# A change to a kernel

A Trainium2 kernel in raw Bass. Each change is traced through the code before it is run; then its result is given, and at the end why.

## The inputs

From the reference program:

~~~python
D_MODEL = 1024
BATCH = 1
SEQ = 512
DEPTH = 2
HEAD_DIM = 64
ROT_DIM = HEAD_DIM // 4
ROPE_THETA = 500000.0
NORM_EPS = 1e-6
Q_BLOCK = 128
D_FF = 2816
SB_HEADS = 4
NSA_HEADS = 8
NSA_GROUPS = 2
NSA_HPG = NSA_HEADS // NSA_GROUPS
NSA_CMP_LEN = 32
NSA_CMP_STRIDE = 16
NSA_CMP_HIDDEN = 2 * HEAD_DIM
NSA_SEL_LEN = 64
NSA_SEL_N = 16
NSA_WINDOW = 512
NSA_FORCED_SCORE = 1.0e4
DSA_HEADS = 4
DSA_IDX_HEADS = 8
DSA_IDX_DIM = 32
DSA_IDX_ROT = DSA_IDX_DIM // 4
DSA_TOPK = 256
SB_W = SB_HEADS * HEAD_DIM
NSA_QW = NSA_HEADS * HEAD_DIM
NSA_KVW = NSA_GROUPS * HEAD_DIM
DSA_QW = DSA_HEADS * HEAD_DIM
IN_WIDTHS = (SB_W, SB_W, SB_W,
             NSA_QW, NSA_KVW, NSA_KVW, NSA_KVW, NSA_KVW, NSA_KVW, NSA_KVW, 3 * NSA_HEADS,
             DSA_QW, HEAD_DIM, HEAD_DIM, DSA_IDX_HEADS * DSA_IDX_DIM, DSA_IDX_DIM, DSA_IDX_HEADS)
D_IN = sum(IN_WIDTHS)
DEPTH_2 = 1
HEADS_PER_GROUP = 8
DILATED_GROUPS = ((128, 1), (512, 4), (2048, 16))
N_GROUPS = len(DILATED_GROUPS)
def setup_inputs(seed=0):
    out = dict(first_inputs(seed))
    for name, value in second_inputs(seed + 1).items():
        if name != "x":
            out[name + "_2"] = value
    return out
def setup_inputs(seed=0):
    import zlib
    import numpy as np
    out = dict(_drawn_inputs(seed))
    spreads = {}
    factors = {'ffn1_norm': 2.922,
     'nsa_q_norm': 8.0,
     'nsa_k_norm': 8.0,
     'dsa_q_norm': 8.0,
     'dsa_k_norm': 8.0,
     'ffn2_norm': 4.012,
     'b_glu_2': 24.033,
     'b_conv_ln_2': 24.805,
     'rel_bias_table_2': 8.0,
     'g_pre_mix_2': 8.0,
     'b_dw_2': 31.689,
     'g_conv_ln_2': 8.0,
     'b_conv_out_2': 37.349,
     'g_post_mix_2': 8.0,
     'g_pre_ffn_2': 7.27,
     'g_post_ffn_2': 8.0}
    for name, (base, spread) in spreads.items():
        noise = np.random.default_rng([zlib.crc32(name.encode()), seed]).standard_normal(out[name].shape)
        drawn = base * np.exp(spread * noise) if base else spread * noise
        out[name] = jnp.asarray(drawn.astype(out[name].dtype))
    for name, factor in factors.items():
        out[name] = (out[name] * factor).astype(out[name].dtype)
    return out
~~~

## The kernel

This version passes the check below. Parts that the changes do not touch are left out, as marked.

~~~python
import math
import itertools
from contextlib import ExitStack
import numpy as np
import concourse.bass as bass
from concourse import mybir
P = 128
F32 = mybir.dt.float32
F32R = mybir.dt.float32r
ALU = mybir.AluOpType
ACT = mybir.ActivationFunctionType
AX = mybir.AxisListType
D, S, L = 1024, 512, 2
KD = D // P
TB = S // P
# ... lines 16 to 20 left out
UNIT = 8 * P
# ... lines 22 to 25 left out
HD, G, SB_H = 64, 2, 4
STRIDE, NC = 16, 32
# ... lines 28 to 32 left out
CU = S + CW - 1
BW = 640
B2_WIDTHS = dict(b_value=KD, b_gate=KD, b_dw=KD, w_dw=KD * CW, g_ln=KD, b_ln=KD, b_conv_out=KD, g_post_mix=KD, g_post_ffn=KD)
B2 = {n: (sum(list(B2_WIDTHS.values())[:i]), w) for i, (n, w) in enumerate(B2_WIDTHS.items())}
B2_COLS = sum(B2_WIDTHS.values())
SBUF_END = 229344
class Place:
    def __init__(self, nc, start):
        self.nc, self.at, self.most = nc, start, start
    def tensor(self, name, cols, dtype=F32):
        t = self.nc.alloc_sbuf_tensor_at(name, [P, cols], dtype, offset=self.at)
        self.at += -(-cols * 4 // 32) * 32
        assert self.at <= 229368, (name, self.at)
        return t
def program(nc, A, out, layers=L, dumps=()):
    n_units = A["units"].shape[0]
    fixed = Place(nc, 16512)
    x_at = fixed.at
    x = fixed.tensor("x", KD * S)
    h_hi_at = fixed.at
    h_hi = fixed.tensor("h_hi", KD * S, F32R)
    h_lo = fixed.tensor("h_lo", KD * S, F32R)
    raw = [fixed.tensor(f"unit_raw{s}", UNIT) for s in range(SLOTS)]
    w_hi, w_lo = [], []
    for i in range(SLOTS):
        if i == GATE_SLOTS:
            w_idle_at = fixed.at
        w_hi.append(fixed.tensor(f"unit_hi{i}", UNIT, F32R))
        w_lo.append(fixed.tensor(f"unit_lo{i}", UNIT, F32R))
    cst = fixed.tensor("constants", A["constants"].shape[1])
# ... lines 63 to 68 stand in the diff
    ssq = fixed.tensor("ssq", S)
    diag = val[0]
    ident, ones = cst[:, 0:P], cst[:, P:2 * P]
    inv_d_sq = cst[:, 2 * P:3 * P]
    inv_d = inv_d_sq[:, 0:1]
    arena = fixed.at
# ... lines 75 to 83 left out
    part3 = Place(nc, mix.at)
    mix.at += 64
    o_hi = part3.tensor("o_hi", KD * S, F32R)
    o_lo = part3.tensor("o_lo", KD * S, F32R)
    m_hi = part3.tensor("m_hi", KD * S, F32R)
    m_lo = part3.tensor("m_lo", KD * S, F32R)
    mc_at = mix.at
    mc = mix.tensor("mixer_constants", A["mixer_constants"].shape[1])
    heads_at = mix.at
    heads_t = mix.tensor("heads_t", 12 * S)
    v_nat = mix.tensor("v_nat", TB * 512)
    small = mix.tensor("small", TB * SMALL)
    sb_t = mix.tensor("sb_t", 4 * S)
    kc_at = mix.at
# ... lines 98 to 102 left out
    before = Place(nc, o_t_at)
    xc = [(part1 if q % 2 else before).tensor(f"xc{q}", 4 * XW[q % 2], F32R) for q in range(4)]
    assert before.at <= o_t_at + KD * S * 4 + 64
    zn = [part1.tensor(f"zn{i}", 512) for i in range(TB)]
# ... lines 107 to 109 left out
    hid = [part1.tensor(f"hid{i}", NC if i < 2 else P) for i in range(4)]
# ... lines 111 to 115 left out
    def xc_moved(q, g, rows, first):
        return xc[q][rows, :].bitcast(F32).rearrange("p (n g w) -> p n g w", n=2, g=G)[:, :, g, first:first + S]
    def xc_blocks(q, part, i):
        at = STRIDE * (q % 2) + 2 * i + 1
# ... lines 120 to 130 stand in the diff
    kc_lo = nc.alloc_sbuf_tensor_at("kc_lo", [P, NC], F32R, offset=kc_at)
    picked, mask_k = idle.tensor("picked", S), idle.tensor("mask_k", S)
    spread_c = [idle.tensor(f"spread_c{i}", S) for i in range(2)]
# ... lines 134 to 144 stand in the diff
    sig_c = [part3.tensor(f"sig_c{i}", S) for i in range(3)]
    part = [silu_tile for silu_tile in (part3.tensor(f"part{i}", S) for i in range(2))]
    norm_heads = (8, 8, 2)
    def w2(kv):
# ... lines 149 to 154 left out
    tri, mask_c, mask_strict, mask_cmp = const(P), const(S), const(P), const(TB * NC)
# ... lines 156 to 159 left out
    one_col = ones[:, 0:1]
    y = nc.alloc_sbuf_tensor_at("y", [P, KD * S], F32, offset=h_hi_at)
    b2 = nc.alloc_sbuf_tensor_at("block2_columns", [P, B2_COLS], F32, offset=SBUF_END - B2_COLS * 4)
# ... lines 163 to 170 left out
    ya = nc.alloc_sbuf_tensor_at("ya", [P, KD * S], F32, offset=merge.at)
# ... lines 172 to 175 left out
    o_lo2 = nc.alloc_sbuf_tensor_at("o_lo2", [P, 4 * S], F32R, offset=merge.at)
    sig2 = [merge.tensor(f"sig2_{i}", 2 * S) for i in range(3)]
    sig2.append(nc.alloc_sbuf_tensor_at("sig2_3", [P, 2 * S], F32, offset=sq_at))
# ... lines 179 to 187 left out
    neg_s2 = [neg_s2, nc.alloc_sbuf_tensor_at("neg_s2_1", [P, 1280], F32, offset=sq_at)] + [over_x.tensor(f"neg_s2_{i}", 1280) for i in (2, 3)]
# ... lines 189 to 194 left out
    y_mix = nc.alloc_sbuf_tensor_at("y_mix", [P, KD * S], F32, offset=c_hi_at)
# ... lines 196 to 203 left out
    bank = [nc.alloc_psum_tensor(f"bank{i}", [P, S], F32) for i in range(8)]
# ... lines 205 to 212 left out
    gate_sent = sem("gate_sent")
    stored, x_final, x_final_pool = sem("stored"), sem("x_final"), sem("x_final_pool")
    bias_made, bias_stored = sem("bias_made"), sem("bias_stored")
    bias_in = [sem(f"bias_in{i}") for i in range(2)]
# ... lines 217 to 223 stand in the diff
        s[n] = sem(n)
    nums = [v.num for v in s.values()]
    assert nums == list(range(nums[0], nums[0] + len(nums)))
    phase_sems = range(nums[0], nums[-1] + 1)
# ... lines 228 to 239 left out
    def split_hi(act, r, u):
# ... lines 241 to 243 left out
        nc.scalar.activation(w_hi[u % SLOTS][:], raw[u % SLOTS][:], ACT.Copy).then_inc(unit_hi, 1)
    def split_lo(dve, r, u):
        dve.wait_ge(unit_hi, SLOTS * r + u + 1)
        nc.vector.tensor_tensor(w_lo[u % SLOTS][:], raw[u % SLOTS][:], w_hi[u % SLOTS][:].bitcast(F32),
                                ALU.subtract).then_inc(unit_lo, 1)
    MIX1_UNITS, MIX1_EMPTY = 28, (26, 27)
    def first_gate_hi(act, r):
# ... lines 251 to 255 left out
        nc.scalar.activation(w_hi[u % SLOTS][:], raw[u % SLOTS][:], ACT.Copy).then_inc(unit_hi, 1 + len(MIX1_EMPTY))
    def first_gate_lo(dve, r):
        u = MIX1_UNITS
        dve.wait_ge(unit_hi, SLOTS * r + u + 1)
        nc.vector.tensor_tensor(w_lo[u % SLOTS][:], raw[u % SLOTS][:], w_hi[u % SLOTS][:].bitcast(F32),
                                ALU.subtract).then_inc(unit_lo, 1 + len(MIX1_EMPTY))
    def three(out_ap, w_h, w_l, r_h, r_l, first, last):
        nc.tensor.matmul(out_ap, w_h, r_h, start=first, stop=False)
        nc.tensor.matmul(out_ap, w_h, r_l, start=False, stop=False)
        return nc.tensor.matmul(out_ap, w_l, r_h, start=False, stop=last)
    def unit_product(pe, r, u, dst, hi, lo, k0=0, n=8, first=True, last=True, late=None, each=None):
# ... lines 267 to 277 left out
    def unit_part(pe, r, u, dst, first, end, arrive=False):
# ... lines 279 to 299 left out
    def tile_sum_pe(pe, k, no, dst, done, squares=None):
# ... lines 301 to 306 left out
    def spread_pe(pe, use):
        pe.wait_ge(s["stat_diag"], TB * (use + 1))
        nc.tensor.matmul(bank[6][:], ones, diag[:], start=True, stop=True).then_inc(s["rstd"], 1)
# ... lines 310 to 323 left out
    def scaled_hi(act, xk, hk, gain):
        nc.scalar.activation(hk, xk, ACT.Copy, scale=gain).then_inc(s["h_hi"], 1)
    def scaled_lo(dve, xk, hk, lk, gain, no):
        dve.wait_ge(s["h_hi"], no)
        nc.vector.scalar_tensor_tensor(out=lk, in0=xk, scalar=gain, in1=hk.bitcast(F32), op0=ALU.mult,
                                       op1=ALU.subtract).then_inc(s["h_lo"], 1)
# ... lines 330 to 379 left out
    def ffn_act(act, f, r, g=None, last=False):
        fence(act, f)
        stats_act(act, 0, eps_col[:, 0:1])
        with act.Fori(0, FT // 2) as i:
            for t in range(2):
# ... lines 385 to 389 left out
                nc.scalar.activation(act_hi[:, bass.ds(2 * i * S + t * S, S)], val[t][:], ACT.Copy).then_inc(s["act_hi"], 1)
# ... lines 391 to 406 left out
    def ffn_dve(dve, f, r, g=None, last=False):
# ... lines 408 to 414 left out
        with dve.Fori(0, FT // 2) as i:
            for t in range(2):
# ... lines 417 to 430 left out
                nc.vector.tensor_tensor(act_lo[:, a], val[t][:], act_hi[:, a].bitcast(F32),
                                        ALU.subtract).then_inc(s["act_lo"], 1)
        rd = r + FT // 2
        def down(i, final=False):
            for t in range(4):
# ... lines 436 to 440 left out
                if last:
                    ins = nc.vector.tensor_copy(y[:, a], bank[4 + t % 2][:])
                else:
                    ins = nc.vector.scalar_tensor_tensor(out=x[:, a], in0=bank[4 + t % 2][:], scalar=0.5, in1=x[:, a],
# ... lines 445 to 465 left out
    VALUE_BANKS, KV_BANKS, TURN_BANKS = [3, 4, 5, 6], (2, 1), (7, 0, 7, 0)
    def chunk_banks(c):
        return NAT_BANKS[c % 2] if c < 3 else VALUE_BANKS
    def natural_unit(pe, r, u, banks, k0, nk, cols, first, last, read=None, made=None, arrive=False, used=1, between=None):
# ... lines 470 to 512 left out
        unit_part(pe, r, 1, bank[1], 0, SPREAD_AT, arrive=True)
# ... lines 514 to 547 left out
        nc.tensor.transpose(bank[KV_BANKS[0]][:, 0:NC], kcn[0:NC, 0:P], ident[0:NC, 0:NC]).then_inc(s["cmp_turned"], 1)
        pe.wait_ge(s["t_out"], 3 * TB)
        gate_products(pe, r + 7, 0, 0, 24)
    def compress(pe, r, u, i):
        q = (u - 17) // 2
        if q == 0 and i == 0:
            pe.wait_ge(s["xc_in"], 16 * 8)
            pe.wait_ge(s["t_out"], TB + 1)
        if i == 0:
            pe.wait_ge(unit_lo, SLOTS * r + u + 1)
        dst = bank[KV_BANKS[q // 2]][:, 0:G * NC].rearrange("p (g c) -> p g c", g=G)
# ... lines 559 to 561 left out
    def mix1_act(act, f, r, l):
        fence(act, f)
        act.dma_start(mc[:], A["mixer_constants"]).then_inc(s["mixer_in"], 16)
        act.dma_start(gn[:], A["mixer_gains"][l]).then_inc(s["mixer_in"], 16)
        act.dma_start(x_kept, x[:]).then_inc(s["x_sent"], 16)
# ... lines 567 to 573 left out
        act.wait_ge(s["mixer_in"], 32)
        for u in range(MIX1_UNITS):
            def out_t(c, b):
                act.wait_ge(s["turned"], 4 * c + b + 1)
                src = bank[turn_bank(c, b)][:, 0:512].rearrange("p (j t) -> p j t", j=4)
                dst = heads_t[:, 4 * c * S:4 * (c + 1) * S].rearrange("p (j t) -> p j t", j=4)[:, :, b * P:(b + 1) * P]
                for lo, hi, scale in {0: ((0, 4, QS),), 1: ((0, 2, 1.0), (2, 4, QS)), 2: ((0, 4, 1.0),)}[c]:
                    a = nc.scalar.activation(dst[:, lo:hi, :], src[:, lo:hi, :], ACT.Copy, scale=scale)
                a.then_inc(s["t_out"], 1)
# ... lines 583 to 593 left out
            if u in (1, 2, 3, 4):
                q = u - 1
                act.wait_ge(s["x_val"], q + 1)
                act.wait_ge(s["pad"], 1)
                for g in range(G):
                    a = nc.scalar.activation(xc_made(q, 0, g), val[q % 2][64 * g:64 * g + 64, :], ACT.Copy)
                a.then_inc(s["x_hi"], 1)
            if u in (3, 4, 5, 6):
                q = u - 3
                act.wait_ge(s["x_hi"], q + 1)
                act.wait_ge(s["x_lo"], q + 1)
                act.dma_start(xc_moved(q, 0, slice(64, 128), 0), xc_moved(q, 0, slice(0, 64), 1)).then_inc(s["xc_in"], 16)
                act.dma_start(xc_moved(q, 1, slice(0, 64), 1), xc_moved(q, 1, slice(64, 128), 0)).then_inc(s["xc_in"], 16)
            if u in ends:
                if u == 9:
                    act.wait_ge(s["stat_rs"], 1)
                for b in range(TB):
# ... lines 611 to 613 left out
                    if c == 1 or c == 2:
                        act.wait_ge(s["turned"], 4 * (c - 1) + b + 1)
                    if c < 2:
                        nc.scalar.activation(zn[b][:], z[:], ACT.Copy, scale=rstd).then_inc(s["zn"], 1)
                    elif c == 2:
                        nc.scalar.activation(zn[b][:, 0:384], z[:, 0:384], ACT.Copy, scale=rstd)
                        nc.scalar.activation(small[:, b * SMALL:(b + 1) * SMALL], z[:, 416:512], ACT.Copy, scale=rstd)
                        nc.scalar.activation(zn[b][:, 384:512].rearrange("p (n d) -> p n d", n=4),
                                             z[:, 384:416].unsqueeze(1).to_broadcast([P, 4, IDX_D]), ACT.Copy, scale=rstd).then_inc(s["zn"], 1)
                    else:
                        nc.scalar.activation(v_nat[:, b * 512:(b + 1) * 512], z[:], ACT.Copy, scale=rstd)
            for c in range(3):
                for b, at in enumerate((10, 10, 11, 11) if c < 2 else (10, 10, 10, 10)):
                    if u == at + 4 * c:
                        n = norm_heads[c]
                        act.wait_ge(s["head_sum"], 4 * c + b + 1)
                        nc.scalar.activation(hstd[:, b * 8:b * 8 + n], hss[:, b * 8:b * 8 + n], ACT.Sqrt,
                                             bias=eps_col[:, 0:1], scale=1.0 / HD).then_inc(s["head_std"], 1)
            if u in (20, 23):
                kv = 0 if u == 20 else 1
                act.wait_ge(unit_used, SLOTS * r + (19 if kv == 0 else 23) + 1 + 1)
                for g in range(G):
                    n = 1 if kv == 0 else 4
                    nc.scalar.activation(hid[2 * kv + g][:, 0:n * NC].rearrange("p (n c) -> p n c", n=n),
                                         bank[KV_BANKS[kv]][:, g * NC:(g + 1) * NC].unsqueeze(1).to_broadcast([P, n, NC]), ACT.Silu).then_inc(s["hid"], 1)
            if u == 20:
                act.wait_ge(s["zn"], 12)
                sm = small[:].rearrange("p (b c) -> p b c", b=TB)
                nc.scalar.activation(sm[:, :, GATE:GATE + 24], sm[:, :, GATE:GATE + 24], ACT.Sigmoid).then_inc(s["gates"], 1)
            if u == 21:
                act.wait_ge(s["cmp_keys"], 1)
                nc.scalar.activation(kcn[0:NC, 0:P], bank[KV_BANKS[0]][0:NC, 128:256], ACT.Copy).then_inc(s["zn"], 1)
            if u == 24:
                act.wait_ge(s["head_sum"], 13)
                nc.scalar.activation(hstd[0:NC, 0:2], hss[0:NC, 0:2], ACT.Sqrt, bias=eps_col[0:NC, 0:1],
                                     scale=1.0 / HD).then_inc(s["head_std"], 1)
        act.wait_ge(s["vcb_zero"], 1)
        act.wait_ge(s["cmp_mm"], 1)
# ... lines 652 to 654 left out
        act.wait_ge(s["cmp_turned"], 1)
# ... lines 656 to 658 left out
        act.wait_ge(s["x_sent"], 16)
    def mix1_dve(dve, f, r):
        fence(dve, f)
        steps = [0]
        def link(ins):
            steps[0] += 1
            ins.then_inc(s["dve_step"], 1)
            dve.wait_ge(s["dve_step"], steps[0])
# ... lines 667 to 669 left out
        def squares(q, z, rows, n):
            dve.wait_ge(s["zn"], q + 1)
            if q > 0:
                dve.wait_ge(s["head_sum"], q)
                dve.wait_ge(s["roped"], q // 4 * 4)
            link(nc.vector.tensor_tensor(zsq[rows, 0:n * HD], z[rows, 0:n * HD], z[rows, 0:n * HD], ALU.mult))
            b = q % 4 if q < 12 else 0
            nc.vector.tensor_reduce(hss[rows, b * 8:b * 8 + n], zsq[rows, 0:n * HD].rearrange("p (h d) -> p h d", d=HD),
                                    AX.X, ALU.add).then_inc(s["head_sum"], 1)
# ... lines 679 to 689 left out
        def normalise(q, z, rows, n, gain, cos, sin):
            b = q % 4 if q < 12 else 0
            p = rows.stop
            dve.wait_ge(s["head_std"], q + 1)
# ... lines 694 to 699 left out
        for u in range(MIX1_UNITS):
# ... lines 701 to 704 left out
            if u in (1, 2, 3, 4):
                q = u - 1
                if q == 0:
                    dve.wait_ge(s["mixer_in"], 32)
                    for t in xc[1::2]:
                        z = nc.vector.memset(t[:].bitcast(F32).rearrange("p (n w) -> p n w", w=XW[1])[:, :, S:XW[1]], 0.0)
                    z.then_inc(s["pad"], 1)
                if q >= 2:
                    dve.wait_ge(s["x_lo"], q - 1)
                dve.wait_ge(unit_used, SLOTS * r + 2 + 1)
                link(nc.vector.tensor_tensor(val[q % 2][:], bank[q // 2][:], rs_full[:], ALU.mult))
                nc.vector.tensor_tensor(val[q % 2][:].rearrange("p (c l) -> p c l", l=STRIDE),
                                        val[q % 2][:].rearrange("p (c l) -> p c l", l=STRIDE),
                                        pe_t(q).unsqueeze(1).to_broadcast([P, S // STRIDE, STRIDE]), ALU.add).then_inc(s["x_val"], 1)
                dve.wait_ge(s["x_hi"], q + 1)
                for g in range(G):
                    z = nc.vector.tensor_tensor(xc_made(q, 1, g), val[q % 2][64 * g:64 * g + 64, :], xc_made(q, 0, g).bitcast(F32), ALU.subtract)
                z.then_inc(s["x_lo"], 1)
            if 2 <= u < 6:
                dve.wait_ge(unit_used, SLOTS * r + u + 1 + 1)
                nc.vector.scalar_tensor_tensor(out=sb_t[:, (u - 2) * S:(u - 1) * S], in0=bank[u][:], scalar=QS if u < 4 else 1.0,
                                               in1=rs_full[:], op0=ALU.mult, op1=ALU.mult).then_inc(s["sb_out"], 1)
            if u == 18:
                for b in range(TB):
                    squares(8 + b, zn[b], every, norm_heads[2])
            for c in range(3):
                for pair, at in enumerate((10, 11) if c < 2 else (12, 13)):
# ... lines 732 to 735 left out
                    if c < 2:
                        for b in blocks:
                            squares(4 * c + b, zn[b], every, n)
                    for b in blocks:
                        last = normalise(4 * c + b, zn[b], every, n, gn[:, c * 512:c * 512 + n * HD],
                                         cos16[:, b * 16:(b + 1) * 16], sin16[:, b * 16:(b + 1) * 16])
                        if c == 2:
                            link(last)
                            last = rope(zn[b][:, 128:512], every, 12, IDX_D, 4, cos8[:, b * 8:(b + 1) * 8], sin8[:, b * 8:(b + 1) * 8])
                        last.then_inc(s["roped"], 1)
            if u == 6:
                nc.vector.memset(vc_blk[:], 0.0).then_inc(s["vcb_zero"], 1)
            if u == 22:
                rows = slice(0, NC)
                squares(12, kcn, rows, 2)
                normalise(12, kcn, rows, 2, gn[0:NC, 1152:1280], cos_c[0:NC, :], sin_c[0:NC, :]).then_inc(s["roped"], 1)
        dve.wait_ge(s["gates"], 1)
# ... lines 753 to 755 left out
    SLOTS2 = JOBS * TB
    ORDER = (0, 2, 1, 3)
    QK_ORDER = (4, 0, 1, 2, 3, 5, 6, 7, 8)
# ... lines 759 to 765 stand in the diff
        if bt < 4:
            c = ORDER[j % 4]
            t, key = 2 * (bt % 2) + c % 2, 4 + bt // 2
# ... lines 769 to 796 left out
    def ring_uses(q):
        b, at = divmod(q, JOBS)
# ... lines 799 to 802 left out
        if b < TB and at == CMP_TURN:
            uses += [("turned", b, 0)]
# ... lines 805 to 809 left out
    ring_no = {use: k for k, use in enumerate(use for q in range(SLOT_END + 1) for use in ring_uses(q))}
    def ring_bank(use):
        return bank[2 + ring_no[use] % 3]
    def group_no(b, k):
# ... lines 814 to 824 stand in the diff
        if n:
            e, i = divmod(at, 24)
            assert i + n <= 24
            gate_pieces[q] = (e, i, i + n)
# ... lines 829 to 839 left out
    def gate_hi(act, r, e):
        act.wait_ge(raw_full[e % SLOTS], 16 * (r + e // SLOTS + 1))
        act.wait_ge(unit_used, SLOTS * r + e)
        nc.scalar.activation(w_hi[e % GATE_SLOTS][:], raw[e % SLOTS][:], ACT.Copy).then_inc(unit_hi, 1)
    def gate_lo(dve, r, e):
        dve.wait_ge(unit_hi, SLOTS * r + e + 1)
        nc.vector.tensor_tensor(w_lo[e % GATE_SLOTS][:], raw[e % SLOTS][:], w_hi[e % GATE_SLOTS][:].bitcast(F32),
                                ALU.subtract).then_inc(unit_lo, 1)
    def gate_copy(act, r, e, sent):
        act.wait_ge(unit_used, SLOTS * r + e + 2)
        act.wait_ge(gate_sent, sent + 16 * e)
        nc.scalar.activation(gate_z[:], bank[7][:], ACT.Copy).then_inc(s["gate_z"], 1)
# ... lines 852 to 855 left out
    def mix2_pe(pe, f, r):
# ... lines 857 to 875 left out
        def turn(n, kb):
            pe.wait_ge(s["job_exp"], 4 * n + 4)
            dst = ring(("turn", n, kb))
# ... lines 879 to 881 left out
        def values(n, kb):
# ... lines 883 to 888 left out
            dst = o_bank_of(b, bt // 2)
# ... lines 890 to 899 left out
        def spread_weights(b, k):
            pe.wait_ge(s["coef"], group_no(b, k) + 1)
            dst = ring(("spread", b, k))
            for i in range(4 if k < 2 else 2):
                for h in range(2):
                    m = place(b, 2 * k + i // 2, i % 2 + 2 * h) if k < 2 else place(b, 4, 2 * i + h)
                    mm = nc.tensor.matmul(dst[64 * h:64 * h + 64, i * P:(i + 1) * P], coef[:, m:m + 1].to_broadcast([P, HD]), ident,
# ... lines 907 to 912 left out
        def compressed(b):
            if b == 0:
                pe.wait_ge(s["split_lo"], 10)
            dst = [ring(("compressed", b, g)) for g in range(G)]
            for h in range(4):
                query = slice(h * S + b * P, h * S + (b + 1) * P)
                for p, (q, k) in enumerate(((qk_hi, kc_hi), (qk_hi, kc_lo), (qk_lo, kc_hi))):
                    for g in range(G):
                        half = slice(64 * g, 64 * g + 64)
                        mm = nc.tensor.matmul(dst[g][:, h * NC:(h + 1) * NC], q[half, query], k[half, :], start=(p == 0), stop=(p == 2))
            mm.then_inc(s["ring_in"], 2)
        def compressed_turn(b):
            pe.wait_ge(s["cmp_scaled"], b + 1)
            dst = ring(("turned", b, 0))
            for g in range(G):
                mm = nc.tensor.transpose(dst[:, g * P:(g + 1) * P], cmp_p[:, g * P:(g + 1) * P], ident)
            mm.then_inc(s["ring_in"], 1)
        def compressed_values(b):
            pe.wait_ge(s["ring_out"], ring_no["turned", b, 0] + 1)
            dst = ring(("compressed out", b, 0))
            for i in range(4):
                for g in range(G):
                    mm = nc.tensor.matmul(dst[64 * g:64 * g + 64, i * P:(i + 1) * P], vc_blk[:, i * P + 64 * g:i * P + 64 * g + 64],
                                          cmp_t[:, g * P:(g + 1) * P], start=True, stop=True, skip_group_check=True)
            mm.then_inc(s["ring_in"], 1)
        def stick(h, slot):
            half = slice(64 * (h % 2), 64 * (h % 2) + 64)
            if slot in Z_MADE:
                i = Z_MADE.index(slot)
                if i == 0 and h > 0:
                    pe.wait_ge(s["sb_out"], h)
                elif i > 0:
                    pe.wait_ge(s["sb_zm"], 3 * h + i)
                for j in STICK_BLOCKS[i]:
                    at = SB_OFF[j] - 512 * i
                    mm = nc.tensor.matmul(bank[6][:, at:at + S - j * P], sb_t[half, (2 + h // 2) * S + j * P:(2 + h // 2) * S + (j + 1) * P],
                                          sb_t[half, (h // 2) * S + j * P:(h // 2) * S + S], start=True, stop=True)
# ... lines 950 to 964 stand in the diff
                for j in range(TB):
                    n = S - j * P
                    mm = nc.tensor.matmul(bank[6][:, j * P:S], v_nat[:, j * 512 + (h // 2) * P:j * 512 + (h // 2 + 1) * P],
                                          sb_z[:, SB_OFF[j]:SB_OFF[j] + n], start=(j == 0), stop=(j == 3))
# ... lines 969 to 999 left out
    def mix2_act(act, f, r, l):
        fence(act, f)
        nc.scalar.preload_act_table_set("natural_log_exp_and_others")
        def stick(h, slot):
            if slot == EXP_SLOT:
                act.wait_ge(s["sb_zm"], 3 * (h + 1))
                nc.scalar.activation(sb_a[:], sb_z[:], ACT.Abs).then_inc(s["sb_abs"], 1)
            elif slot == EXP_SLOT + 1:
                act.wait_ge(s["sb_abs"], h + 1)
                nc.scalar.activation(sb_a[:], sb_a[:], ACT.Exp, scale=-1.0).then_inc(s["sb_e"], 1)
            elif slot == LN_SLOT:
                act.wait_ge(s["sb_e"], h + 1)
                nc.scalar.activation(sb_a[:], sb_a[:], ACT.Ln, bias=one_col).then_inc(s["sb_ln"], 1)
            elif slot == W_SLOT:
                act.wait_ge(s["sb_d"], 3 * (h + 1))
                nc.scalar.activation(sb_z[:], sb_z[:], ACT.Exp).then_inc(s["sb_w"], 1)
            elif slot == OUT_SLOT:
# ... lines 1017 to 1022 stand in the diff
        for i, t in enumerate(QK_ORDER):
            nc.scalar.activation(qk_hi_tile(t), tile(heads_t, t), ACT.Copy).then_inc(s["split_hi"], 1)
        nc.scalar.activation(kc_hi[:], kc_t[:], ACT.Copy).then_inc(s["split_hi"], 1)
        for q in range(SLOT_END + 1):
            b, at = divmod(q, JOBS)
            if 1 <= q <= SLOTS2:
# ... lines 1029 to 1033 left out
                nc.scalar.activation(prob[n % 2][:, c * S:c * S + w], neg_s[(q - 1) % 2][:, 0:w], ACT.Exp, scale=-1.0,
                                     bias=neg_m[:, m:m + 1], accum_out=den[:, m:m + 1]).then_inc(s["job_exp"], 1)
            if gate_ended(q):
                gate_copy(act, r, gate_ended(q), 16 * GATE_UNITS * l)
            if tile_of(q):
# ... lines 1039 to 1042 left out
                nc.scalar.activation(prob_t[t % 3][:], src[:], ACT.Copy).then_inc(s["ring_out"], 1)
            for ib, h in index_heads(q):
                m = 8 * (ib - 1) + h
                src = arrives(("index", ib, h))
                if m >= 2:
                    act.wait_ge(s["idx_acc"], m - 1)
                nc.scalar.activation(relu[m % 2][:, 0:(ib + 1) * P], src[:, 0:(ib + 1) * P], ACT.Relu).then_inc(s["ring_out"], 1)
            if b < TB and at == CMP_SCORES:
                for g in range(G):
                    src = arrives(("compressed", b, g))
                    if g == 0 and b > 0:
                        act.wait_ge(s["ring_in"], ring_no["turned", b - 1, 0] + 1)
                    nc.scalar.activation(cmp_s[:, g * P:(g + 1) * P], src[:, 0:P], ACT.Copy).then_inc(s["ring_out"], 1)
            if b < TB and at == CMP_TURN:
                src = arrives(("turned", b, 0))
# ... lines 1058 to 1063 stand in the diff
            if spread(q):
                g, w = group_no(*spread(q)), 512 if spread(q)[1] < 2 else 256
                src = arrives(("spread", *spread(q)))
                if g >= 2:
                    act.wait_ge(s["o_out"], g - 1)
                nc.scalar.activation(spread_c[g % 2][:, 0:w], src[:, 0:w], ACT.Copy).then_inc(s["ring_out"], 1)
# ... lines 1070 to 1076 left out
    def mix2_pool(pool, f, l):
        fence(pool, f)
        pool.dma_start(gates_kept[0], gate_z[:]).then_inc(gate_sent, 16)
        for q in range(SLOT_END + 1):
            if gate_ended(q):
                pool.wait_ge(s["gate_z"], gate_ended(q))
                pool.dma_start(gates_kept[gate_ended(q)], gate_z[:]).then_inc(gate_sent, 16)
# ... lines 1084 to 1092 left out
    def mix2_dve(dve, f, r):
        fence(dve, f)
        steps = [0]
        def link(ins):
# ... lines 1097 to 1102 stand in the diff
                i = Z_READ.index(slot)
                dve.wait_ge(s["sb_z"], 3 * h + i + 1)
                if i == 0 and h > 0:
                    dve.wait_ge(s["sb_o"], h)
                for j in STICK_BLOCKS[i]:
                    at, n, src = SB_OFF[j], S - j * P, SB_OFF[j] - 512 * i
                    if n > P:
                        nc.vector.tensor_copy(sb_z[:, at + P:at + n], bank[6][:, src + P:src + n])
                    ins = nc.vector.tensor_tensor(sb_z[:, at:at + P], bank[6][:, src:src + P], mask_strict, ALU.add)
                ins.then_inc(s["sb_zm"], 1)
            if slot == SP_SLOT:
# ... lines 1114 to 1119 stand in the diff
                at, n = 512 * i, 512 if i < 2 else 256
                nc.vector.tensor_tensor(sb_z[:, at:at + n], sb_z[:, at:at + n], bank[6][:, 0:n], ALU.subtract).then_inc(s["sb_d"], 1)
        def index_sum(b, h):
            m, n = 8 * (b - 1) + h, (b + 1) * P
            dve.wait_ge(s["ring_out"], ring_no["index", b, h] + 1)
            if h > 0:
                dve.wait_ge(s["idx_acc"], m)
            prev = index_s[:, 0:n] if h else mask_c[:, 512 - n:512]
            nc.vector.scalar_tensor_tensor(out=index_s[:, 0:n], in0=relu[m % 2][:, 0:n], scalar=sm[:, b, GATE + 24 + h:GATE + 25 + h],
                                           in1=prev, op0=ALU.mult, op1=ALU.add).then_inc(s["idx_acc"], 1)
        def compressed_shift(b):
# ... lines 1131 to 1135 left out
            nc.vector.tensor_tensor(cs, cs, cmp_m[:, 0:8].unsqueeze(2).to_broadcast([P, 8, NC]), ALU.subtract).then_inc(s["cmp_sub"], 1)
# ... lines 1137 to 1146 left out
        def weigh(b, k):
            m, n = place(b, 2 * k), 8 if k < 2 else 4
            dve.wait_ge(s["job_exp"], m + n)
            ins = nc.vector.reciprocal(coef[:, m:m + n], den[:, m:m + n])
            if k < 2:
                link(ins)
                for e in range(2):
                    c4 = coef[:, m + 4 * e:m + 4 * e + 4].rearrange("p (g h) -> p g h", g=G)
                    gates = gate_of(b)[:, 1 + k, :].rearrange("p (g h) -> p g h", g=G)[:, :, 2 * e:2 * e + 2]
                    ins = nc.vector.tensor_tensor(c4, c4, gates, ALU.mult)
            ins.then_inc(s["coef"], 1)
# ... lines 1158 to 1171 left out
        def reduce(a):
# ... lines 1173 to 1178 left out
            nc.vector.tensor_tensor_reduce(out=neg_s[a % 2][:, 0:n], in0=bank[a % 2][:, 0:n], in1=mask, scale=-1.0, scalar=3e38,
                                           op0=ALU.add, op1=ALU.min, accum_out=neg_m[:, m:m + 1]).then_inc(s["job_red"], 1)
            if b > 0 and j < 16:
                src = index_s if j == 0 else picked
                if j == 0:
                    dve.wait_ge(s["idx_acc"], 8 * b)
# ... lines 1185 to 1188 left out
        for i, t in enumerate(QK_ORDER):
            dve.wait_ge(s["split_hi"], i + 1)
            nc.vector.tensor_tensor(tile(qk_lo, t), tile(heads_t, t), qk_hi_tile(t).bitcast(F32), ALU.subtract).then_inc(s["split_lo"], 1)
        dve.wait_ge(s["split_hi"], 10)
        nc.vector.tensor_tensor(kc_lo[:], kc_t[:], kc_hi[:].bitcast(F32), ALU.subtract).then_inc(s["split_lo"], 1)
# ... lines 1194 to 1251 left out
    def mix3_act(act, f, r, gn_col, l):
# ... lines 1253 to 1258 left out
        for t in range(KD):
            nc.scalar.activation(tile(o_hi, t), tile(o_t, t), ACT.Copy).then_inc(s["o_hi"], 1)
# ... lines 1261 to 1266 left out
        for u in range(MERGE_UNITS):
# ... lines 1268 to 1273 left out
            act.wait_ge(s["ab_scaled"], m + 1)
            nc.scalar.activation(sig_ab[m % 2][:], sig_ab[m % 2][:], ACT.Sigmoid).then_inc(s["sig_ab"], 1)
            if m == 0:
                act.dma_start(x[:], x_kept).then_inc(s["x_back"], 16)
            act.wait_ge(s["m_val"], m + 1)
            nc.scalar.activation(tile(m_hi, m), val[0][:], ACT.Copy).then_inc(s["m_hi"], 1)
# ... lines 1280 to 1290 left out
    def mix3_dve(dve, f, r, gn_col):
        def scale_ab(m):
            dve.wait_ge(s[f"sig_in{m % 2}"], 16 * (m // 2 + 1))
            ab = sig_ab[m % 2][:].rearrange("p (e t) -> p e t", e=2)
            nc.vector.tensor_tensor(ab, ab, rs_full[:].unsqueeze(1).to_broadcast([P, 2, S]), ALU.mult).then_inc(s["ab_scaled"], 1)
# ... lines 1296 to 1301 left out
        for t in range(KD):
            dve.wait_ge(s["o_hi"], t + 1)
            nc.vector.tensor_tensor(tile(o_lo, t), tile(o_t, t), tile(o_hi, t).bitcast(F32), ALU.subtract).then_inc(s["o_lo"], 1)
            if t == 1:
                split_lo(dve, r, GATE_SLOTS)
        for u in range(MERGE_UNITS):
# ... lines 1308 to 1326 left out
            nc.vector.tensor_tensor(tile(m_lo, m), val[0][:], tile(m_hi, m).bitcast(F32), ALU.subtract).then_inc(s["m_lo"], 1)
# ... lines 1328 to 1383 left out
    def blk1_pe(pe, f, r):
# ... lines 1385 to 1446 left out
        def slot(p, t, lag):
# ... lines 1448 to 1484 left out
    def blk1_act(act, f, r):
# ... lines 1486 to 1512 left out
        def slot(p, t):
# ... lines 1514 to 1553 left out
            nc.scalar.activation(tile(qk[PAIRS % 2], e % 2), bank[e % 2][:], ACT.Copy).then_inc(s["gate_z"], 1)
    def blk1_dve(dve, f, r):
# ... lines 1556 to 1569 left out
        at = [0]
        def convolve(count, tiles):
            while count > 0 and at[0] < len(taps) and taps[at[0]][0] < tiles:
# ... lines 1573 to 1577 left out
                if k == 0:
                    dve.wait_ge(s["glu"], c + 1)
                    ins = nc.vector.tensor_scalar(val[0][:], u_conv[:, u0:u0 + S], w, bc("b_dw", c), ALU.mult, ALU.add)
                else:
                    dst = val[0][:] if k < CW - 1 else u_conv[:, u0 + CW - 1:u0 + CU]
                    ins = nc.vector.scalar_tensor_tensor(out=dst, in0=u_conv[:, u0 + k:u0 + k + S], scalar=w, in1=val[0][:],
# ... lines 1584 to 1615 left out
        def biased(n, burst):
            dve.wait_ge(s["job_sc"], n + burst + 1)
            for e in ((0, 2, 1), (4, 3, 5))[burst]:
                g, a, (_, h, b) = e // 2, n + e % 2, job2(n + e % 2)
                c0, w = spans(b)[0][g]
# ... lines 1621 to 1636 left out
        def slot(p, t):
# ... lines 1638 to 1687 left out
        unit_part(pe, r, 0, bank[2], 0, KD, arrive=True)
# ... lines 1689 to 1745 left out
    def blk2_act(act, f, r):
# ... lines 1747 to 1804 left out
        for u in range(8, MIX_FIRST):
# ... lines 1806 to 1820 left out
            if m is not None:
                act.wait_ge(s["m_val"], m + 1)
                nc.scalar.activation(tile(m_hi2, m), val[m % 2][:], ACT.Copy).then_inc(s["m_hi"], 1)
# ... lines 1824 to 1837 left out
    def blk2_dve(dve, f, r):
        fence(dve, f)
        dve.sem_inc(s["x_new"], 2)
        for t in range(4):
            dve.wait_ge(s["o_hi"], t + 1)
            nc.vector.tensor_tensor(tile(o_lo2, t), bank[t % 2][:], tile(o_hi2, t).bitcast(F32), ALU.subtract).then_inc(s["o_lo"], 1)
        dve.wait_ge(s["mean"], 1)
        for k in range(KD):
            uk = u_conv[:, k * CU + CW - 1:(k + 1) * CU]
            nc.vector.tensor_tensor(uk, uk, bank[5][:], ALU.subtract).then_inc(s["centred"], 1)
# ... lines 1848 to 1851 left out
        for k in range(KD + 1):
# ... lines 1853 to 1857 left out
            if k >= 1:
                dve.wait_ge(s["c_hi"], k)
                nc.vector.tensor_tensor(tile(c_lo, k - 1), val[(k - 1) % 2][:], tile(c_hi, k - 1).bitcast(F32),
                                        ALU.subtract).then_inc(s["c_lo"], 1)
# ... lines 1862 to 1865 left out
        for u in range(8, MIX_FIRST):
# ... lines 1867 to 1881 left out
            nc.vector.tensor_tensor(tile(m_lo2, m), val[m % 2][:], tile(m_hi2, m).bitcast(F32), ALU.subtract).then_inc(s["m_lo"], 1)
# ... lines 1883 to 1896 left out
    def blk2_pool(pool, f):
# ... lines 1898 to 1906 left out
        pool.wait_ge(s["x_back"], 16)
# ... lines 1908 to 1927 left out
    with nc.Block() as block:
# ... lines 1929 to 1990 left out
        def _(dve):
# ... lines 1992 to 2000 left out
                split_lo(dve, 0, u)
            for m in range(1, KD):
                dve.wait_ge(s["sq"], m + 1)
                if m >= 2:
                    dve.wait_ge(s["ssq_add"], m - 1)
                nc.vector.tensor_tensor(ssq[:], ssq[:], sq[m % 2][:], ALU.add).then_inc(s["ssq_add"], 1)
            dve.wait_ge(consts_loaded, 16)
            with dve.Fori(0, L) as l:
                r, f = l * PER_LAYER, l * PHASES
                ffn_dve(dve, f, r, 3 * KD * l + KD)
                mix1_dve(dve, f + 1, r + 17)
                mix2_dve(dve, f + 2, r + 24)
                mix3_dve(dve, f + 3, r + 28, 3 * KD * l + 2 * KD)
# ... lines 2014 to 2038 left out
def down_units(w):
    tiles = column_tiles(w)
    units = np.zeros((KD, 3, P, 8, P), np.float32)
    for j, n in enumerate((8, 8, 6)):
# ... lines 2043 to 2049 left out
def mixer_units(a, l):
    w, parts, at = a["w_in"][l], {}, 0
# ... lines 2052 to 2057 left out
    turned = np.concatenate([parts[n] for n in ("nkc", "nvc", "sb_q", "sb_k")], 1)
# ... lines 2059 to 2061 left out
    gates = whole_units(a["w_gate"][l]).reshape(3, KD, P, UNIT)
# ... lines 2063 to 2098 left out
def mixer_constants():
# ... lines 2100 to 2104 left out
    tables = [by_block(x) for x in (*rope_table(t, 16), *rope_table(t, 8))]
# ... lines 2106 to 2153 left out
~~~

## The check

Each version is built for the chip and then run in the instruction-level simulator with its race detector on. The run must end, and the outputs must be finite and agree with the reference within bounds. A version can fail by a data race, a semaphore race, a deadlock, NaN or inf, wrong values, a read of memory that it has not written, or a refusal by the build. The simulator fills memory that was never written with NaN and refuses most reads of bytes that still belong to an earlier tile. The race detector takes semaphore waits and drains, with what follows from them, as order. Queue order serves between TensorE's matmuls and transposes, except in the row-tile case below; on another engine it does not order a compute instruction's write after an earlier compute instruction's read, whatever the distance. It also counts as data races, when nothing orders them, two engines on one PSUM bank and 32-partition quadrant, reads included; two matmuls from different row tiles of one tiling mode into one bank and quadrant; and two Pool instructions in which different Q7 cores both read or both write the same 16 partitions, the cores being counted from each operand's start partition. A wait on an engine's compute instruction covers its earlier compute instructions. Most reads of SBUF or PSUM bytes last written under another tensor's name are refused, padding included.

## Change 1, to the kernel above

~~~diff
--- before.py
+++ after.py
@@ -63,6 +63,7 @@
     gains = fixed.tensor("gains", A["gains"].shape[1])
     tiny = fixed.tensor("norm_small", 8)
     eps_col = fixed.tensor("eps_col", 2)
+    val_at = fixed.at
     val = [fixed.tensor(f"val{i}", S) for i in range(2)]
     sq_at = fixed.at
     sq = [fixed.tensor(f"sq{i}", S) for i in range(2)]
@@ -120,11 +121,14 @@
         return xc_part(q, part)[:, :, at:at + STRIDE * (NC - 1) + 1:STRIDE]
     part2 = Place(nc, mix.at)
     sb_z = part2.tensor("sb_z", 1280)
+    sb_a_at = part2.at
     sb_a = part2.tensor("sb_a", 1280)
     relu, neg_s, index_s = val, sq, ssq
+    prob_at = part2.at
     prob = [part2.tensor(f"prob{i}", 4 * S) for i in range(2)]
     prob_t = [part2.tensor(f"prob_t{i}", S) for i in range(3)]
     idle = Place(nc, w_idle_at)
+    tri_r = part2.tensor("tri_r", P, F32R)
     qk_hi = nc.alloc_sbuf_tensor_at("qk_hi", [P, KD * S], F32R, offset=x_at)
     dk_hi = idle.tensor("dk_hi", S, F32R)
     qk_lo = nc.alloc_sbuf_tensor_at("qk_lo", [P, 9 * S], F32R, offset=heads_at)
@@ -134,11 +138,16 @@
     part_o = idle.tensor("part_o", S)
     cmp_t, gate_z = idle.tensor("cmp_t", 256), idle.tensor("gate_z", S)
     tables = Place(nc, mc_at + 4 * (3 * P + S))
-    neg_m, den, coef = tables.tensor("neg_m", 80), idle.tensor("den", 80), idle.tensor("coef", 80)
+    neg_m, den, coef = tables.tensor("neg_m", 80), idle.tensor("den", 80), part2.tensor("coef", 80)
     kc_hi = tables.tensor("kc_hi", NC, F32R)
     assert tables.at <= heads_at
     cmp_m, top8 = idle.tensor("cmp_m", 16), idle.tensor("top8", 8)
+    ones_r = idle.tensor("ones_r", P, F32R)
     assert idle.at <= w_idle_at + 2 * (SLOTS - GATE_SLOTS) * UNIT * 4
+    sb_lo = nc.alloc_sbuf_tensor_at("sb_lo", [P, 1280], F32R, offset=sb_a_at)
+    prob_r = [nc.alloc_sbuf_tensor_at(f"prob_r{i}", [P, 4 * S], F32R, offset=prob_at + 4 * S * 4 * i) for i in range(2)]
+    val_r = [nc.alloc_sbuf_tensor_at(f"val_r{i}", [P, S], F32R, offset=val_at + S * 4 * i) for i in range(2)]
+    cmp_r = nc.alloc_sbuf_tensor_at("cmp_r", [P, 256], F32R, offset=part2.at)
     cmp_s = part2.tensor("cmp_s", 256)
     cmp_p = cmp_s
     sig_ab = [part3.tensor(f"sig_ab{i}", 2 * S) for i in range(2)]
@@ -217,7 +226,7 @@
     s = {}
     for n in ("gains_in bias_tab_in bias_mm bias_out_a bias_out_v glu qk_out o_out conv job_parts mean centred c_norm c_val c_hi c_lo ya_out x_post y_norm block_made sig_kept "
               "sq_summed stat_sum stat_std stat_rs stat_diag rstd h_f32 h_hi h_lo "
-              "dve_step x_val x_hi x_lo pad sb_out v_out t_out turned roped small_out hid cmp_mm cmp_keys cmp_turned mixer_in zn head_sum head_std gates vcb_zero x_sent x_back gate_z ab_scaled sig_in0 sig_in1 "
+              "dve_step x_val x_hi x_lo pad sb_hi sb_lo sb_out v_out t_out turned roped small_out hid cmp_mm cmp_keys cmp_turned mixer_in zn head_sum head_std gates vcb_zero x_sent x_back gate_z ab_scaled sig_in0 sig_in1 "
               "job_red job_sc job_exp job_tr job_pv pt_out ring_in ring_out o_part gate up sig_ab rs_out xc_in split_hi split_lo coef cmp_scaled sb_z sb_sp sb_c sb_w sb_o sb_d sb_zm sb_abs sb_e sb_ln idx_acc "
               "cmp_exp cmp_sub merged_o o_hi o_lo o_tr sig branches part_sum m_val m_hi m_lo "
               "silu prod act_hi act_lo x_new sq zeroed ssq_add").split():
@@ -759,7 +768,22 @@
     SB_OFF = {0: 0, 1: 512, 3: 896, 2: 1024}
     STICK_BLOCKS = ((0,), (1, 3), (2,))
     Z_MADE, Z_READ, SUM_MADE, SUM_READ = (0, 2, 4), (1, 3, 5), (11, 13, 15), (12, 14, 16)
-    EXP_SLOT, LN_SLOT, SP_SLOT, W_SLOT, PV_SLOT, OUT_SLOT = 6, 8, 10, 17, 19, 19
+    EXP_SLOT, LN_SLOT, SP_SLOT, LO_SLOT, W_SLOT, PV_SLOT, OUT_SLOT = 6, 8, 9, 10, 17, 19, 19
+    SB_CHUNKS = ((0, 512), (512, 512), (1024, 256))
+    def stick_hi(h, i):
+        if i == 2:
+            t = cmp_r
+        elif h < TB - 1:
+            return prob_r[i][:].rearrange("p (c t) -> p c t", t=S)[:, :, S - P:S]
+        else:
+            t = val_r[i]
+        return t[:].rearrange("p (c t) -> p c t", t=P)
+    def stick_lo(i):
+        at, n = SB_CHUNKS[i]
+        return sb_lo[:, at:at + n].rearrange("p (c t) -> p c t", t=P)
+    def stick_sum_of(h, j):
+        i, c0, n = {0: (0, 0, 4), 1: (1, 0, 3), 3: (1, 3, 1), 2: (2, 0, 2)}[j]
+        return stick_hi(h, i)[:, c0:c0 + n, :], stick_lo(i)[:, c0:c0 + n, :]
     def job(a):
         b, j = divmod(a, JOBS)
         bt = j // 4
@@ -814,11 +838,11 @@
         return 3 * b + k
     def o_bank_of(b, k):
         return bank[5]
-    GATE_FILL = ((7, 5, 7, 7, 9, 1, 11, 9, 4, 11, 6, 0, 7, 4, 8, 3, 8, 1, 7, 0),
-                 (7, 10, 3, 3, 9, 9, 9, 9, 6, 11, 4, 0, 3, 4, 2, 2, 3, 6, 5, 0),
-                 (3, 5, 1, 3, 5, 11, 4, 7, 6, 7, 4, 0, 3, 0, 3, 0, 1, 1, 4, 0),
-                 (2, 7, 0, 1, 2, 7, 8, 7, 2, 7, 0, 0, 0, 0, 4, 4, 4, 5, 0, 0),
-                 (1, 1, 1, 1, 1, 1, 1, 1))
+    GATE_FILL = ((7, 5, 7, 6, 9, 2, 10, 8, 6, 10, 6, 4, 4, 7, 8, 4, 5, 7, 7, 0),
+                 (7, 3, 3, 2, 8, 10, 1, 8, 7, 9, 4, 4, 3, 7, 4, 2, 2, 6, 5, 0),
+                 (2, 9, 0, 2, 4, 10, 8, 6, 6, 6, 3, 2, 1, 3, 2, 0, 0, 1, 4, 0),
+                 (1, 6, 0, 0, 3, 4, 7, 6, 3, 6, 0, 2, 0, 3, 3, 5, 3, 6, 0, 0),
+                 (2, 2, 1, 1, 1, 1, 2, 2))
     GATE_FIRST = 12
     gate_pieces, gate_end, at = {}, {0: -1}, 24 + GATE_FIRST
     for q, n in enumerate(itertools.chain(*GATE_FILL)):
@@ -950,15 +974,15 @@
                 mm.then_inc(s["sb_z"], 1)
             if slot in SUM_MADE:
                 i = SUM_MADE.index(slot)
-                pe.wait_ge(s["sb_sp"], h + 1)
+                pe.wait_ge(s["sb_lo"], h + 1)
                 if i > 0:
                     pe.wait_ge(s["sb_d"], 3 * h + i)
                 for j in STICK_BLOCKS[i]:
                     at, n = SB_OFF[j] - 512 * i, S - j * P
-                    mm = nc.tensor.matmul(bank[6][:, at:at + n], tri, sb_a[:, SB_OFF[j]:SB_OFF[j] + n], start=True, stop=(j == 3))
-                    for jj in range(j + 1, TB):
-                        mm = nc.tensor.matmul(bank[6][:, at + (jj - j) * P:at + n], ones, sb_a[:, SB_OFF[jj]:SB_OFF[jj] + S - jj * P],
-                                              start=False, stop=(jj == 3))
+                    for jj in range(j, TB):
+                        w, dst = tri_r[:] if jj == j else ones_r[:], bank[6][:, at + (jj - j) * P:at + n].rearrange("p (c t) -> p c t", t=P)
+                        for e, a in enumerate(stick_sum_of(h, jj)):
+                            mm = nc.tensor.matmul(dst, w, a, start=(jj == j and e == 0), stop=(jj == 3 and e == 1))
                 mm.then_inc(s["sb_c"], 1)
             if slot == PV_SLOT:
                 pe.wait_ge(s["sb_w"], h + 1)
@@ -1017,6 +1041,13 @@
                 act.wait_ge(s["sb_o"], h + 1)
                 rows = slice(64 * (h % 2), 64 * (h % 2) + 64)
                 nc.scalar.activation(o_t[rows, (h // 2) * S:(h // 2 + 1) * S], bank[6][rows, :], ACT.Copy).then_inc(s["sb_out"], 1)
+        def stick_high(h):
+            act.wait_ge(s["sb_sp"], h + 1)
+            if h == TB - 1:
+                act.wait_ge(s["idx_acc"], 8 * (TB - 1))
+            for i, (first, n) in enumerate(SB_CHUNKS):
+                a = nc.scalar.activation(stick_hi(h, i), sb_a[:, first:first + n].rearrange("p (c t) -> p c t", t=P), ACT.Copy)
+            a.then_inc(s["sb_hi"], 1)
         def arrives(use):
             act.wait_ge(s["ring_in"], ring_no[use] + 1)
             return ring_bank(use)
@@ -1058,6 +1089,7 @@
                 if b > 0:
                     act.wait_ge(s["ring_in"], ring_no["compressed out", b - 1, 0] + 1)
                 nc.scalar.activation(cmp_t[:], src[:, 0:256], ACT.Copy).then_inc(s["ring_out"], 1)
+                stick_high(b)
             if b < TB and at == CMP_OUT:
                 src = arrives(("compressed out", b, 0))
                 nc.scalar.activation(block_of(2, 4, b), src[:].rearrange("p (i t) -> p i t", i=4), ACT.Copy).then_inc(s["ring_out"], 1)
@@ -1097,6 +1129,8 @@
             steps[0] += 1
             ins.then_inc(s["dve_step"], 1)
             dve.wait_ge(s["dve_step"], steps[0])
+        nc.vector.tensor_copy(tri_r[:], tri)
+        nc.vector.tensor_copy(ones_r[:], ones)
         sm = small[:].rearrange("p (b c) -> p b c", b=TB)
         def stick(h, slot):
             if slot in Z_READ:
@@ -1114,6 +1148,12 @@
                 dve.wait_ge(s["sb_ln"], h + 1)
                 nc.vector.scalar_tensor_tensor(out=sb_a[:], in0=sb_z[:], scalar=0.0, in1=sb_a[:], op0=ALU.max,
                                                op1=ALU.add).then_inc(s["sb_sp"], 1)
+            if slot == LO_SLOT:
+                dve.wait_ge(s["sb_hi"], h + 1)
+                for i, (first, n) in enumerate(SB_CHUNKS):
+                    a = sb_a[:, first:first + n].rearrange("p (c t) -> p c t", t=P)
+                    ins = nc.vector.tensor_tensor(stick_lo(i), a, stick_hi(h, i).bitcast(F32), ALU.subtract)
+                ins.then_inc(s["sb_lo"], 1)
             if slot in SUM_READ:
                 i = SUM_READ.index(slot)
                 dve.wait_ge(s["sb_c"], 3 * h + i + 1)
~~~

### Trace

1. The hunks in order.
 - `val_at` names the start of `val`.
 - `sb_a_at` and `prob_at` are recorded, and `tri_r` (512 B, F32R) joins `part2`.
 - `coef` (320 B) moves from `idle` to `part2`, and `ones_r` (512 B) joins `idle`.
 - Aliases are added: `sb_lo` over `sb_a`, `prob_r` over `prob`, `val_r` over `val`, `cmp_r` over `cmp_s`.
 - Semaphores `sb_hi` and `sb_lo` are added.
 - `SP_SLOT` goes from 10 to 9 and `LO_SLOT` is 10. The helpers `stick_hi`, `stick_lo` and `stick_sum_of` are new.
 - `GATE_FILL` is redistributed.
 - The PE sum in bank 6 uses F32R hi and lo parts.
 - ACT gains `stick_high`, called at `CMP_TURN`.
 - DVE gains two constant copies and the `LO_SLOT` subtraction.

2. Space in `idle`: `dk_hi` 2048, `picked` and `mask_k` 4096, `spread_c` 4096, `part_o` 2048, `cmp_t` 1024, `gate_z` 2048, `den` 320, `cmp_m` 64, `top8` 32, `ones_r` 512. The sum is 16288. The assert allows 2 × (SLOTS − GATE_SLOTS) × 4096. The old sum was 16096, which needs a slot difference of at least 2, so the bound is at least 16384 and 96 B remain. `part2` grows by 832 B. Its base is left out, so that total cannot be formed.

3. Alias offsets. `prob` tiles are 8192 B each and `prob_r` steps by `4 * S * 4` = 8192. `val_r` steps by 2048, as `val` does. `cmp_r` takes `part2.at` just before `cmp_s` does, and 512 + 320 keeps 32-byte alignment. All four coincide with their targets.

4. Chunk indices. `SB_OFF` is {0: 0, 1: 512, 3: 896, 2: 1024}. Block 0 is chunk 0, parts 0–3. Block 1 is chunk 1, parts 0–2. Block 3 starts at 896 = 512 + 384, which is chunk 1, part 3. Block 2 is chunk 2, parts 0–1. `stick_sum_of` gives exactly these. For j=1, jj=2 the destination is columns 128:384 of bank 6, shape [P,2,128], and the operand has 2 parts. For j=0, jj=3 it is 384:512 with one part. For j=3 the destination is 384:512 with one part. Shapes agree.

5. Accumulation flags. For j=0, `start` is true only at jj=0, e=0, which covers all 512 columns; later ones add, and stop falls on jj=3, e=1. For slot 13, j=1 finishes columns 0:384, then j=3 starts at 384:512. The Trainium skill's PSUM page says that `first_mm` clears the bits of the bank and not its data. Block 1 is already complete, so nothing is lost. The e=1 matmul of j=3 adds to its own e=0 result.

6. Numerics and legality. Both matmul operands are F32R: `tri_r` and `ones_r` from DVE copies, the high parts from ACT copies, the low parts from DVE with F32R output. If the constants hold zeros and ones they are exact, and hi + lo carries the value well past single F32R precision. The operands are in SBUF and the output is PSUM F32. No mixed pair of dtypes appears.

7. Who writes `tri_r` and `ones_r` first? DVE does, after `fence(dve, f)`, with no increment. PE first reads them after `pe.wait_ge(s["sb_lo"], h + 1)`, set by a later DVE instruction. A wait covers earlier ones of that engine. `tri` itself survives: `tables` starts at 3P + S columns, past `tri`, `mask_c`, `mask_strict` and `mask_cmp` (TB·NC = 128).

8. Does `prob_r` meet live probabilities? For h=0..2 the high part occupies columns 384:512 of each 512-column chunk. Exponentials write `c * S:c * S + w`; causal width at block b is at most (b+1)·128, so 384 at b=2. Bytes are disjoint. Block 3's first exponential comes on ACT at q=61, if JOBS is 20 as the rows of `GATE_FILL` suggest. ACT has by then passed `W_SLOT` of block 2 with `act.wait_ge(s["sb_d"], 3 * (h + 1))` = 9. That needs DVE past `sb_c` 9, hence PE finished reading `prob_r`. The exponential then rewrites full rows under the name `prob` before transposes read them.

9. Does `val_r` at h=3 meet the index relus? `act.wait_ge(s["idx_acc"], 8 * (TB - 1))` waits for 24, which is all of blocks 1–3. Each `index_sum` waited on `ring_out`, so both the ACT writes and DVE reads are ordered. Is 24 reached in time? `reduce` at j=0 of block 3 already waits for `8 * b` = 24, early in the block, so this adds no cycle.

10. `cmp_r` overwrites `cmp_p`. ACT has waited for `("turned", b, 0)`, and PE had waited for `cmp_scaled`, so the transposes and the scaling are complete. Could DVE still read the compressed scores for selection? With 512 tokens and blocks of 64 there are 8 blocks against `NSA_SEL_N` = 16, so no ranking of them is needed. ACT also waits for `sb_sp` ≥ b+1, which covers DVE work before slot 9. The next `CMP_SCORES` write follows this block's `sb_d` wait on ACT, so PE's reads of `cmp_r` at slots 11–15 are over. Both 128-column halves are rewritten under `cmp_s`.

11. The `sb_a` chain. DVE writes it and increments `sb_sp`; ACT copies it and increments `sb_hi`; DVE waits `sb_hi` and writes `sb_lo` in place. The intervening round trip orders DVE's read after its own write. Each subtraction reads and writes the same chunk elementwise. PE reads under the name `sb_lo`. The next head's Abs writes all of `sb_a` after the `sb_d` wait.

12. Can the new waits close a cycle? ACT waits `sb_sp` at `CMP_TURN`; DVE gives it at slot 9 after `sb_ln`, issued by ACT at slot 8. DVE waits `sb_hi` at slot 10, and PE waits `sb_lo` at slot 11. This needs `CMP_TURN` at ACT after slot 8 and the scaling on DVE before slot 10. The value of `CMP_TURN` and the call order are left out. Moving `SP_SLOT` to 9 fits a value of 9 or 10, but no printed line proves it.

13. `GATE_FILL`. Old rows sum to 115 + 105 + 68 + 60 + 8 = 356. New rows sum to 122 + 95 + 69 + 58 + 12 = 356. Starting from 36, new boundaries fall as 7+5 → 48; 7+6+9+2 → 72; 10+8+6 → 96; 10+6+4+4 → 120; 7+8+4+5 → 144; 7+7+7+3 → 168; 3+2+8+10+1 → 192; 8+7+9 → 216; 4+4+3+7+4+2 → 240; 2+6+5+2+9 → 264; 2+4+10+8 → 288; 6+6+6+3+2+1 → 312; 3+2+1+4+1+6+3+4 → 336; 7+6+3+6+2 → 360; 3+3+5+3+6+2+2 → 384; a last 8 → 392. The assert `i + n <= 24` holds throughout, and the end equals the old 392.

14. `coef` in `part2`: `weigh` writes it and `spread_weights` reads it after `s["coef"]`, unchanged. Its new bytes border `tri_r` and `cmp_s` without overlap.

15. No fault follows from the printed lines. The riskiest access is the high part inside `prob`, closed by `act.wait_ge(s["sb_d"], 3 * (h + 1))` before block 3's exponentials. Residual risk lies in the unseen `CMP_TURN` and the `part2` end address. The forecast is that the check is passed.

Verdict before the run: it passes the check (chance of passing: 80 in 100).

### Result

The version passed the check. It also gave the right result on a Trainium2 chip.

## Why change 1 passed

A near version read memory that it had not written, or went out of bounds:

~~~text
RuntimeError: Attempt to read data for sbuf tensor constants_65 (id: 22) accessed memory that's potentially conflicting with
  - ones_r_64 (line 62, 
~~~

From that version to this one:

~~~diff
--- before.py
+++ after.py
@@ -60,5 +60,4 @@
         w_hi.append(fixed.tensor(f"unit_hi{i}", UNIT, F32R))
         w_lo.append(fixed.tensor(f"unit_lo{i}", UNIT, F32R))
-    ones_r = nc.alloc_sbuf_tensor_at("ones_r", [P, P], F32R, offset=fixed.at + P * 4)
     cst = fixed.tensor("constants", A["constants"].shape[1])
     gains = fixed.tensor("gains", A["gains"].shape[1])
@@ -91,5 +90,4 @@
     m_lo = part3.tensor("m_lo", KD * S, F32R)
     mc_at = mix.at
-    tri_r = nc.alloc_sbuf_tensor_at("tri_r", [P, P], F32R, offset=mc_at)
     mc = mix.tensor("mixer_constants", A["mixer_constants"].shape[1])
     heads_at = mix.at
@@ -131,4 +129,5 @@
     prob_t = [part2.tensor(f"prob_t{i}", S) for i in range(3)]
     idle = Place(nc, w_idle_at)
+    tri_r = part2.tensor("tri_r", P, F32R)
     qk_hi = nc.alloc_sbuf_tensor_at("qk_hi", [P, KD * S], F32R, offset=x_at)
     dk_hi = idle.tensor("dk_hi", S, F32R)
@@ -140,8 +139,9 @@
     cmp_t, gate_z = idle.tensor("cmp_t", 256), idle.tensor("gate_z", S)
     tables = Place(nc, mc_at + 4 * (3 * P + S))
-    neg_m, den, coef = tables.tensor("neg_m", 80), idle.tensor("den", 80), idle.tensor("coef", 80)
+    neg_m, den, coef = tables.tensor("neg_m", 80), idle.tensor("den", 80), part2.tensor("coef", 80)
     kc_hi = tables.tensor("kc_hi", NC, F32R)
     assert tables.at <= heads_at
     cmp_m, top8 = idle.tensor("cmp_m", 16), idle.tensor("top8", 8)
+    ones_r = idle.tensor("ones_r", P, F32R)
     assert idle.at <= w_idle_at + 2 * (SLOTS - GATE_SLOTS) * UNIT * 4
     sb_lo = nc.alloc_sbuf_tensor_at("sb_lo", [P, 1280], F32R, offset=sb_a_at)
@@ -1131,4 +1131,5 @@
             dve.wait_ge(s["dve_step"], steps[0])
         nc.vector.tensor_copy(tri_r[:], tri)
+        nc.vector.tensor_copy(ones_r[:], ones)
         sm = small[:].rearrange("p (b c) -> p b c", b=TB)
         def stick(h, slot):
@@ -2045,5 +2046,4 @@
                 nc.vector.tensor_tensor(ssq[:], ssq[:], sq[m % 2][:], ALU.add).then_inc(s["ssq_add"], 1)
             dve.wait_ge(consts_loaded, 16)
-            nc.vector.tensor_copy(ones_r[:], ones)
             with dve.Fori(0, L) as l:
                 r, f = l * PER_LAYER, l * PHASES
~~~

The easiest place to break is where the two F32R constants live. In the passing version `ones_r = idle.tensor("ones_r", P, F32R)` and `tri_r = part2.tensor("tri_r", P, F32R)` lie off the bytes of the constants they copy. `nc.vector.tensor_copy(ones_r[:], ones)` and its `tri_r` twin fill them in `mix2_dve`, once per layer, and PE first reads them after `pe.wait_ge(s["sb_lo"], h + 1)`, whose increment comes from a later DVE instruction.

The near version put `ones_r` at `fixed.at + P * 4`, exactly the bytes of `ones`, which is `cst[:, P:2 * P]`, and copied `ones` there once before the layer loop. Bytes last written as `ones_r` were then read as `constants`, which the check refuses and the message states. The read is likely one through `ones`, as in `nc.tensor.matmul(bank[6][:], ones, diag[:], ...)`; the message does not name the instruction. The rule comes from the check and the message.

Giving `ones_r` 512 B in `idle` is probably why `coef` moved: with both there the sum is 16608, above 16384 if `SLOTS - GATE_SLOTS` is 2. The aliases that remain (`prob_r`, `val_r`, `cmp_r`, `sb_lo`) pass because their readers finish before the bytes are rewritten under the older names, and no printed line reads such bytes under an older name before that rewrite. A chip run of the near version: not run.

The trace in hindsight. The forecast was right. Steps 7 to 11 decided it: step 7 finds the writers of `tri_r` and `ones_r` ahead of PE, and steps 8 to 11 close the four aliases. Recounted: 16288 and 16096 bytes in `idle`, 356 for both fill tables, piece ends up to 392, and 24 for `idx_acc`. Step 7 argued that `tri` survives but did not say the same of `ones`, the point at which the near version failed; separate placement in `idle` closes it. Step 2 (the slot difference, the base of `part2`), step 12 (`CMP_TURN`, call order) and step 10 (the selection reads) rested on left-out lines or inference. The pass settles space and deadlock for this build.

To carry over. When a constant gets a rounded copy in another dtype, check whether the copy sits on the original's bytes under a new name and whether any later read still uses the old name before the bytes are rewritten under it; this checker refuses most such reads even if the values are equal.
